# A change to a kernel

A Trainium2 kernel in raw Bass. Each change is traced through the code before it is run; then its result is given, and at the end why.

## The inputs

From the reference program:

~~~python
D_MODEL = 1024
BATCH = 1
SEQ = 256
DEPTH = 1
HEAD_DIM = 64
ROPE_THETA = 500000.0
LN_EPS = 1e-5
NSA_HEADS = 8
NSA_KV_HEADS = 2
CMP_LEN = 32
CMP_STRIDE = 16
CMP_HIDDEN = 128
SEL_BLOCK = 64
SEL_COUNT = 16
WINDOW = 512
NSA_Q_CHUNK = 64
FORCE_BONUS = 1e4
DSA_HEADS = 4
IDX_HEADS = 8
IDX_DIM = 32
DSA_TOPK_MAX = 256
DSA_Q_CHUNK = 128
MEM_HEADS = 4
MEM_LEN = 256
PEER_HEADS = 8
PEER_N_KEYS = 128
PEER_KEY_DIM = 256
PEER_TOPK = 16
PEER_CHUNK = 128
PEER_N_EXPERTS = PEER_N_KEYS * PEER_N_KEYS
DEEPNORM_ALPHA = (2.0 * DEPTH) ** 0.25
DEEPNORM_BETA = (8.0 * DEPTH) ** -0.25
IN_SPLITS = (
    NSA_HEADS * HEAD_DIM,
    6 * NSA_KV_HEADS * HEAD_DIM,
    3 * NSA_HEADS,
    DSA_HEADS * HEAD_DIM,
    2 * HEAD_DIM,
    IDX_HEADS * IDX_DIM,
    IDX_DIM,
    IDX_HEADS,
    MEM_HEADS * HEAD_DIM,
)
IN_WIDTH = sum(IN_SPLITS)
kernel_name = 'hybrid_nsa_dsa_mem_peer_deepnorm'
_drawn_inputs = setup_inputs
def setup_inputs(seed: int = 0) -> dict:
    key = jax.random.key(seed)
    ks = jax.random.split(key, 24)
    f32 = jnp.float32
    d = HEAD_DIM
    nrm = lambda k, shape, s: jax.random.normal(k, shape, f32) * s
    x = nrm(ks[0], (BATCH, SEQ, D_MODEL), 1.0)
    mem = nrm(ks[1], (BATCH, MEM_LEN, D_MODEL), 1.0)
    start = jax.random.randint(ks[2], (BATCH, 1), 0, 2048)
    positions = (start + jnp.arange(SEQ)[None, :]).astype(jnp.int32)
    half = PEER_KEY_DIM // 2
    return {
        'x': x,
        'mem': mem,
        'positions': positions,
        'w_in': nrm(ks[3], (DEPTH, D_MODEL, IN_WIDTH), D_MODEL ** -0.5),
        'nsa_pe_k': nrm(ks[4], (DEPTH, CMP_LEN, d), 0.1),
        'nsa_pe_v': nrm(ks[5], (DEPTH, CMP_LEN, d), 0.1),
        'nsa_cmp_w1_k': nrm(ks[6], (DEPTH, CMP_LEN * d, CMP_HIDDEN), (CMP_LEN * d) ** -0.5),
        'nsa_cmp_w2_k': nrm(ks[7], (DEPTH, CMP_HIDDEN, d), CMP_HIDDEN ** -0.5),
        'nsa_cmp_w1_v': nrm(ks[8], (DEPTH, CMP_LEN * d, CMP_HIDDEN), (CMP_LEN * d) ** -0.5),
        'nsa_cmp_w2_v': nrm(ks[9], (DEPTH, CMP_HIDDEN, d), CMP_HIDDEN ** -0.5),
        'w_mem_kv': nrm(ks[10], (DEPTH, D_MODEL, 2 * MEM_HEADS * d), D_MODEL ** -0.5),
        'w_out': nrm(ks[11], (DEPTH, D_MODEL, D_MODEL), D_MODEL ** -0.5 * DEEPNORM_BETA),
        'ln1_g': 1.0 + nrm(ks[12], (DEPTH, D_MODEL), 0.02),
        'ln1_b': nrm(ks[13], (DEPTH, D_MODEL), 0.02),
        'peer_w_query': nrm(ks[14], (DEPTH, D_MODEL, PEER_HEADS * PEER_KEY_DIM), D_MODEL ** -0.5),
        'peer_sub_keys_1': nrm(ks[15], (DEPTH, PEER_N_KEYS, half), half ** -0.5),
        'peer_sub_keys_2': nrm(ks[16], (DEPTH, PEER_N_KEYS, half), half ** -0.5),
        'peer_u': nrm(ks[17], (DEPTH, PEER_N_EXPERTS, D_MODEL), D_MODEL ** -0.5),
        'peer_v': nrm(ks[18], (DEPTH, PEER_N_EXPERTS, D_MODEL), DEEPNORM_BETA),
        'ln2_g': 1.0 + nrm(ks[19], (DEPTH, D_MODEL), 0.02),
        'ln2_b': nrm(ks[20], (DEPTH, D_MODEL), 0.02),
    }
def setup_inputs(seed=0):
    import zlib
    import numpy as np
    out = dict(_drawn_inputs(seed))
    spreads = {}
    factors = {'nsa_pe_k': 6.483, 'ln2_g': 2.842, 'ln2_b': 2.949}
    for name, (base, spread) in spreads.items():
        noise = np.random.default_rng([zlib.crc32(name.encode()), seed]).standard_normal(out[name].shape)
        drawn = base * np.exp(spread * noise) if base else spread * noise
        out[name] = jnp.asarray(drawn.astype(out[name].dtype))
    for name, factor in factors.items():
        out[name] = (out[name] * factor).astype(out[name].dtype)
    return out
~~~

## The kernel

This version passes the check below. Parts that the changes do not touch are left out, as marked.

~~~python
from contextlib import ExitStack
from itertools import chain
import numpy as np
import concourse.bass as bass
import concourse.mybir as mybir
F32 = mybir.dt.float32
F32R = mybir.dt.float32r
I32 = mybir.dt.int32
U32 = mybir.dt.uint32
ALU = mybir.AluOpType
ACT = mybir.ActivationFunctionType
AX_X = mybir.AxisListType.X
P = 128
D = 1024
S = 256
T = S // P
KD = D // P
HD = 64
SCALE = HD ** -0.5
# ... lines 20 to 26 left out
NK = 128
TK = 16
ALPHA = 2.0 ** 0.25
# ... lines 30 to 33 left out
PI_IN = 3.1415925
N0 = 41
NROUTE = 36
NTURN = 37
GN = S // 4
UR, UH = 5, 3
VR, VH = 8, 4
GB = 3
DVE_PAIR, ACT_PAIR = (0, 1), (2, 3)
POOL_FIRST = (2, 3)
# ... lines 44 to 49 stand in the diff
C_VC, C_VS, C_VW, C_VD, C_GATE, C_IW = 1504, 1632, 1760, 1888, 1952, 1976
C_ALL = 1984
N64 = 19
N32 = 9
CHUNKS = [(0, 512), (512, 512), (1024, 512), (1536, C_ALL - 1536)]
PROJ = [(0, 0), (1, 0), (0, 1), (0, 2), (0, 3), (1, 1), (1, 2), (1, 3)]
DONE = [5, 8]
NQ, KS, KW, DQ, KDD, IQ, IK, KC, VC = 0, 4, 5, 6, 8, 9, 11, 12, 14
SLOTS = 16
HK = TK // 2
# ... lines 60 to 73 left out
K_IOTA, K_ID, K_TRI, K_CB, K_FREQ = 0, 128, 256, 512, 512 + T * NC
K_ALL = K_FREQ + 12
def constants():
# ... lines 77 to 84 left out
    for at, half in ((0, 8), (8, 4)):
        c[:, K_FREQ + at:K_FREQ + at + half] = (500000.0 ** (-np.arange(half) / half)).astype(np.float32)
# ... lines 87 to 101 left out
A_RING = KD * D
# ... lines 103 to 126 left out
def peer_layer_kernel(nc, x, xT, memT, positions, w_tok, w_memq, w_memk, w_memv, w1k, w1v, w2k, w2v, peT,
                      w_out, ln1, wq, subk, uT, pv, ln2, consts, out):
    with ExitStack() as ctx:
        def sb(name, shape, dt=F32):
            return ctx.enter_context(nc.sbuf_tensor(name, shape, dt))
        def sem(name):
            return ctx.enter_context(nc.semaphore(name))
# ... lines 134 to 142 left out
        xs = sb("xs", [P, T, D])
# ... lines 144 to 152 left out
        lnst = sb("lnst", [P, T, 8])
        pos_i = sb("pos_i", [P, T], I32)
        ps = ctx.enter_context(nc.psum_tensor("ps", [P, 8, 512], F32))
        def ar(at, n):
            return arena[:, at:at + n]
# ... lines 158 to 190 left out
        w_t = ar(A_WIN, KD * C_ALL).rearrange("p (k n) -> p k n", k=KD)
# ... lines 192 to 198 left out
        w_mq = ar(A_WMQ, KD * 256).rearrange("p (k n) -> p k n", k=KD)
        w_o = ar(A_WOUT, KD * D).rearrange("p (k n) -> p k n", k=KD)
        ring = ar(A_RING, RING * 1024).rearrange("p (b n) -> p b n", b=RING)
        h = ar(A_H, T * C_ALL).rearrange("p (t n) -> p t n", t=T)
        mq = ar(A_MQ, 1536).rearrange("p (a b s) -> p a b s", a=3, b=2)
# ... lines 204 to 207 left out
        sc = [(rawf[:, 2048:4096] if t == 0 else ar(A_S1, 2048)).rearrange("p (b n) -> p b n", b=2 * PH)
# ... lines 209 to 215 left out
        rt = ar(A_RT, 960)
        flat = ar(A_RT, 960).rearrange("p (a l g b) -> p a l g b", a=2, l=LP, g=2)
        TT = ar(A_TT, SLOTS * S).rearrange("p (s t) -> p s t", s=SLOTS)
        xb = [ar(A_X, 512), ar(A_X + 512, 512), ar(A_X2, 512)]
        PT = ar(A_PT, 1024).rearrange("p (b n) -> p b n", b=2)
        rl = [ar(A_PT, 1024).rearrange("p (i a s) -> p i a s", i=4, a=2),
              ar(A_RING + 5 * 1024, 2048).rearrange("p (i a s) -> p i a s", i=4, a=2)]
        ocs = [oh[:, 1 - t, :, :, :].rearrange("p a b c -> p (a b c)") for t in range(T)]
        ghk = ar(A_CX, 32)
        ghv = ar(A_CX + 32, 256).rearrange("p (g j b) -> p g j b", g=2, j=4)
        vbd = ar(A_CX + 288, 512).rearrange("p (g j n) -> p g j n", g=2, j=4)
        pc = ar(A_CX + 800, 120).rearrange("p (h b) -> p h b", h=8)
        pcp = ar(A_CX + 920, 256).rearrange("p (h b) -> p h b", h=8)
        pcT = ar(A_CX + 1176, 512).rearrange("p (t g s) -> p t g s", t=T, g=2)
        score = xs[:, 1, 0:512].rearrange("p (t s) -> p t s", t=T)
        dbias = xs[:, 1, 512:1024].rearrange("p (t s) -> p t s", t=T)
        top8 = gcoef[:, 0:8]
        x1T = [ar(A_XT0, 1024).rearrange("p (k t) -> p k t", k=KD), ar(A_XT1, 1024).rearrange("p (k t) -> p k t", k=KD)]
        V = ar(A_V, 512).rearrange("p (t b k) -> p t b k", t=T, b=2 * PH)
        IX = ar(A_V + 512, 512).bitcast(U32).rearrange("p (t b k) -> p t b k", t=T, b=2 * PH)
        IF = ar(A_R, 256).rearrange("p (b k) -> p b k", b=2 * PH)
        cand = ar(A_R + 256, PH * NCAND).rearrange("p (h c) -> p h c", h=PH)
        cande = ar(A_R + 656, PH * NCAND).rearrange("p (h c) -> p h c", h=PH)
        tv = ar(A_R + 1056, 128).rearrange("p (h k) -> p h k", h=PH)
        ti = ar(A_R + 1184, 128).bitcast(U32).rearrange("p (h k) -> p h k", h=PH)
        tf = ar(A_R + 1312, 128).rearrange("p (h k) -> p h k", h=PH)
        gs = ar(A_R + 1440, 16)
        ex = ar(A_EX, 768).rearrange("p (t a s) -> p t a s", t=T, a=3)
        te = ar(A_EX + 768, 256).rearrange("p (t h k) -> p t h k", t=T, h=PH)
        eq = [ar(A_EQ, PH * HK * NLEAD), ar(A_EQ + PH * HK * NLEAD, PH * HK * NCAND)]
        assert A_END <= A_WMQ
        G = arena[:, :].rearrange("p (c t) -> p c t", c=NK)
        ln2_sb = ar(0, 2048).rearrange("p (a n) -> p a n", a=2)
# ... lines 249 to 254 stand in the diff
        l_first = [sem(f"l_first{k}") for k in range(KD // 2)]
        l_second = [sem(f"l_second{k}") for k in range(KD // 2)]
        l_w1, l_w2, l_wo, l_ln1 = sem("l_w1"), sem("l_w2"), sem("l_wo"), sem("l_ln1")
        l_ring = [sem(f"l_ring{b}") for b in range(RING)]
        l_sk, l_ln2 = sem("l_sk"), sem("l_ln2")
        warm_zero = sem("warm_zero")
        pe_proj, h_saved = sem("pe_proj"), sem("h_saved")
        x_hi, x_lo, wt_hi, wt_lo = sem("x_hi"), sem("x_lo"), sem("wt_hi"), sem("wt_lo")
        pe_memp, mem_saved = sem("pe_memp"), sem("mem_saved")
        dve_chain = sem("dve_chain")
# ... lines 265 to 281 left out
        pe_rT, rT_saved = sem("pe_rT"), sem("rT_saved")
        table_ready = sem("table_ready")
        pool_first, pool_hot = sem("pool_first"), sem("pool_hot")
        act_dist = sem("act_dist")
        act_lows, act_hot = sem("act_lows"), sem("act_hot")
        dve_hot, pe_g = sem("dve_hot"), sem("pe_g")
        low_saved = sem("low_saved")
        u_in = [sem(f"u_in{b}") for b in range(UR)]
        v_in = [sem(f"v_in{b}") for b in range(VR)]
        u_hi, u_lo, v_hi, v_lo = sem("u_hi"), sem("u_lo"), sem("v_hi"), sem("v_lo")
# ... lines 292 to 297 stand in the diff
        def sums(u):
            t, k, g, heads = UNITS[u]
            c = {"sel": 4 * g, "win": 8 + 4 * g, "dsa": 16, "mem": 20}[k]
            return [gden[:, t, c + j:c + j + 1] for j in heads]
        def last_of(t, k):
            return max(u for u in range(NU) if UNITS[u][0] == t and UNITS[u][1] == k)
        def nth(*event):
            return TURNS.index(event)
        def gate_banks(g):
            return slice(2 + 2 * (g % GB), 4 + 2 * (g % GB))
# ... lines 308 to 321 left out
        def _(sp):
            for k in range(0, KD, 2):
                sp.dma_start(xT_sb[:, k:k + 2, :], xT[:, k:k + 2, :]).then_inc(l_first[k // 2], 16)
                sp.dma_start(w_t[:, k:k + 2, 0:512], w_tok[:, k:k + 2, 0:512]).then_inc(l_first[k // 2], 16)
            for k in range(0, KD, 2):
                sp.dma_start(w_t[:, k:k + 2, 512:1024], w_tok[:, k:k + 2, 512:1024]).then_inc(l_second[k // 2], 16)
            for n, (c0, w) in list(enumerate(CHUNKS))[2:]:
                sp.dma_start(w_t[:, :, c0:c0 + w], w_tok[:, :, c0:c0 + w]).then_inc(l_w[n], 16)
            sp.dma_start(memT_sb, memT).then_inc(l_mT, 16)
            sp.wait_ge(pe_proj, T * len(CHUNKS) - 2)
            sp.dma_start(w_mk, w_memk).then_inc(l_wmk, 16)
            sp.dma_start(w_mv, w_memv).then_inc(l_wmv, 16)
            sp.wait_ge(pe_proj, T * len(CHUNKS) - 1)
            sp.dma_start(w1[:, 0], w1k).then_inc(l_w1, 16)
            sp.dma_start(w1[:, 1], w1v).then_inc(l_w1, 16)
            sp.wait_ge(pe_proj, T * len(CHUNKS))
            sp.dma_start(w_mq, w_memq).then_inc(l_wmq, 16)
            sp.dma_start(xs[:, 0, :], x[:, 0, :]).then_inc(l_x, 16)
            sp.dma_start(w_o, w_out).then_inc(l_wo, 16)
            def load_query(j):
                if j >= RING:
                    sp.wait_ge(pe_q, j - RING + 1)
                sp.dma_start(ring[:, j % RING, :], wq[j % (2 * PH)]).then_inc(l_ring[j % RING], 16)
            def load_u(c):
                if c >= UR:
                    sp.wait_ge(pe_h, c - UR + 1)
                sp.dma_start(u_raw(c), uT[c]).then_inc(u_in[c % UR], 16)
            for j in range(RING - 2):
                load_query(j)
            sp.wait_ge(pe_hid, 2)
            sp.dma_start(ln_sb, ln1.partition_broadcast(P)).then_inc(l_ln1, 16)
            sp.wait_ge(idx_read, 16)
            for j in range(RING - 2, RING):
                load_query(j)
            sp.wait_ge(neg_ready, last_of(1, "dsa") + 1)
            sp.dma_start(xs[:, 1, :], x[:, 1, :]).then_inc(l_x, 16)
            for j in range(RING, 22):
                load_query(j)
            sp.wait_ge(pe_mix, 2 * T)
            sp.wait_ge(x1_ready, 2)
# ... lines 362 to 365 left out
            sp.wait_ge(topped, 1)
# ... lines 367 to 369 left out
                load_query(j)
            for c in range(UR, NK):
                load_u(c)
            for c in range(NK):
                if c == 0:
                    sp.wait_ge(pe_g, GN)
                elif c == 2:
                    sp.wait_ge(pre_gated, GN)
                elif 4 <= c < VR:
                    sp.wait_ge(pe_h, (NK - 2, NK - 1, NK, NK - 4)[c - 4])
# ... lines 380 to 391 stand in the diff
            pool.dma_start(pos_i[:, :], positions).then_inc(l_pos, 16)
            pool.dma_start(pe_sb, peT).then_inc(l_pe, 16)
            pool.dma_start(w2k_sb, w2k).then_inc(l_w2, 16)
            pool.dma_start(w2v_sb, w2v).then_inc(l_w2, 16)
            pool.dma_start(subk_sb, subk).then_inc(l_sk, 16)
            def onehots(g):
                if g >= 2:
                    pool.wait_ge(pe_g, g - 1)
                for q in POOL_FIRST:
                    ins = nc.gpsimd.tensor_scalar(pair[:, g % 2, q, 1, :], iota, tbl[:, 4 * g + q, 0:1], None, ALU.is_equal)
                    if q == POOL_FIRST[-1]:
                        ins.then_inc(pool_first, 1)
                for q in [q for q in range(4) if q not in ACT_HOT[g % len(ACT_HOT)]]:
                    ins = nc.gpsimd.tensor_scalar(hot2[:, g % 2, q, :], iota, tbl[:, 4 * g + q, 1:2], None, ALU.is_equal)
                ins.then_inc(pool_hot, 1)
            pool.wait_ge(table_ready, 1)
            for g in range(GN):
# ... lines 409 to 414 stand in the diff
                return nc.tensor.matmul(o, lhsT, rhs, start=start, stop=stop, skip_group_check=True)
            def advance(work, n):
                for _ in range(n):
                    next(work, None)
            def project_first():
                for k in range(KD):
                    if k % 2 == 0:
                        pe.wait_ge(l_first[k // 2], 32)
                    for t in range(T):
                        last = mm(ps[:, 4 + t, :], xT_sb[:, k, t * P:(t + 1) * P], w_t[:, k, 0:512], k == 0, k == KD - 1)
                        if k == KD - 1:
                            last.then_inc(pe_proj, 1)
            def project(i0, i1):
                for i in range(i0, i1):
                    t, n = PROJ[i]
                    c0, w = CHUNKS[n]
# ... lines 431 to 437 left out
                    for k in range(KD):
# ... lines 439 to 441 left out
                        ts = slice(t * P, (t + 1) * P)
                        products = ((xT_hi[:, k, ts], w_hi[n][:, k, :]), (xT_lo[:, k, ts], w_hi[n][:, k, :]),
                                    (xT_hi[:, k, ts], w_lo[:, k, c0:c0 + w]))
# ... lines 445 to 479 left out
            def turn_tokens():
                pe.wait_ge(l_const, 16)
                pe.wait_ge(roped, 1)
                for s, (kind, c0) in enumerate(src):
                    a = h[:, 0, c0:c0 + P] if kind == "h" else dup[:, c0:c0 + P]
# ... lines 485 to 487 left out
            def turn_later(q):
# ... lines 489 to 492 left out
                for s, (kind, c0) in list(enumerate(src))[4 * q:4 * q + 4]:
                    a = h[:, 1, c0:c0 + P] if kind == "h" else dup[:, c0:c0 + P]
                    last = nc.tensor.transpose(ps[:, 3, (s % 4) * P:(s % 4 + 1) * P], a, ident)
                last.then_inc(pe_tr, 1)
            def index_scores():
                pe.wait_ge(tr_saved, 4)
                for i in range(IDX_H):
                    r = slice(32 * (i % 4), 32 * (i % 4) + 32)
# ... lines 501 to 503 left out
            def index_later(part):
# ... lines 505 to 508 left out
                for a in range(2):
                    for i in (2 * part, 2 * part + 1):
                        r = slice(32 * i, 32 * i + 32)
# ... lines 512 to 552 left out
            def scores(u0):
                jobs = []
                for u in (u0, u0 + 1):
# ... lines 556 to 569 left out
                    for i, j in enumerate(heads):
                        if k in ("sel", "win"):
                            r = slice(64 * g, 64 * g + 64)
                            ops = (TT[r, NQ + j, q0:q1], TT[r, KS if k == "sel" else KW, 0:w])
                        elif k == "dsa":
                            r = slice(64 * (j % 2), 64 * (j % 2) + 64)
                            ops = (TT[r, DQ + j // 2, q0:q1], TT[r, KDD, 0:w])
                        else:
                            r = slice(64 * (j % 2), 64 * (j % 2) + 64)
# ... lines 579 to 592 left out
            def outputs(u):
# ... lines 594 to 602 left out
                for i, j in enumerate(heads):
                    for b in range(nb):
# ... lines 605 to 614 left out
                        else:
                            c0 = (0 if k == "dsa" else S) + j * HD
                            o = ps[:, 7, c0:c0 + HD]
# ... lines 618 to 631 left out
            def mix(t):
# ... lines 633 to 638 left out
                for part in parts:
                    pe.wait_ge(pT_saved, nth("o", t, part) + 1)
                    for half in range(2):
                        for k in range(4 * part, 4 * part + 4):
                            first, final = (part, k % 4) == (parts[0], 0), (part, k % 4) == (parts[1], 3)
                            last = mm(ps[:, 4 * (1 - t) + half, :], oT[t][:, k * P:(k + 1) * P],
                                      w_o[:, k, half * 512:(half + 1) * 512], first, final)
# ... lines 646 to 648 left out
            def turn_x1(t):
# ... lines 650 to 653 left out
                for part in range(2):
                    for i in range(4):
                        last = nc.tensor.transpose(ps[:, 6 + part, i * P:(i + 1) * P],
                                                   xs[:, t, (4 * part + i) * P:(4 * part + i + 1) * P], ident)
# ... lines 658 to 801 left out
            def expert_in(c):
# ... lines 803 to 805 left out
                for k in range(KD):
                    ks = slice(k * P, (k + 1) * P)
# ... lines 808 to 818 left out
            def gates(g):
# ... lines 820 to 822 left out
                if g >= GB:
                    pe.wait_ge(pre_gated, g - GB + 1)
# ... lines 825 to 830 left out
            for c in range(NK):
                if c == NTURN:
                    turn_routes()
                for g in range(GN):
                    if GROUP_AT[g] == c:
                        gates(g)
                expert_in(c)
            def expert_out(c):
                pe.wait_ge(v_lo, c + 1)
                pe.wait_ge(a_lo, c + 1)
                vh, vl = hi[:, v_hi_slot(c), :], lo[:, v_slot(c), :]
                for t in range(T):
# ... lines 843 to 851 stand in the diff
                for c in range(NK - NT, NK):
                    pe.wait_ge(v_lo, c + 1)
                    pe.wait_ge(a_lo, c + 1)
                    vh, vl, at_ = hi[:, v_hi_slot(c), :], lo[:, v_slot(c), :], a_tail[:, c - NK + NT, :, t * P:(t + 1) * P]
                    for m, (part, v) in enumerate(((0, vh), (0, vl), (1, vh))):
                        for half in halves:
                            last = mm(ps[:, 4 + 2 * t + half, :], at_[:, part, :], v[:, half * 512:(half + 1) * 512],
                                      False, c == NK - 1 and m == 2)
                last.then_inc(pe_tail, 1)
        @block.scalar
        def _(act):
# ... lines 863 to 865 left out
            def save_projection(t, n):
                c0, w = CHUNKS[n]
                i = PROJ.index((t, n))
                act.wait_ge(pe_proj, i + 1)
                nc.scalar.copy(h[:, t, c0:c0 + w], ps[:, 4 + i % 2, 0:w]).then_inc(h_saved, 1)
                if n == len(CHUNKS) - 1:
                    nc.scalar.activation(gate[:, t, :, :].rearrange("p h b -> p (h b)"),
                                         ps[:, 4 + i % 2, C_GATE - 1536:C_GATE - 1536 + 24], ACT.Exp, scale=-1.0
# ... lines 874 to 902 left out
            def cmp_exp(t):
                act.wait_ge(cx_ready, t + 1)
                nc.scalar.activation(pc, pc, ACT.Exp, scale=SCALE).then_inc(cx_exp, 1)
# ... lines 906 to 909 left out
            def exps(u):
# ... lines 911 to 913 left out
                for i in range(len(heads)):
                    c = 4 * (u % 4) + i
                    o = xb[u % 3][:, i * w:(i + 1) * w]
                    ins = nc.scalar.activation(o, ps[:, u % 2, i * w:(i + 1) * w] if k == "mem" else o, ACT.Exp,
                                               bias=gneg[:, c:c + 1], scale=SCALE, accum_out=sums(u)[i])
# ... lines 919 to 929 left out
            def root(t):
                act.wait_ge(var1, t + 1)
                nc.scalar.activation(lnst[:, t, 4:5], mean1[:, t, 1:2], ACT.Sqrt, bias=lnst[:, t, 7:8]).then_inc(root1, 1)
# ... lines 933 to 952 left out
            def split_tokens(t):
                if t == 0:
                    for half in l_first:
                        act.wait_ge(half, 32)
                ts = slice(t * P, (t + 1) * P)
                nc.scalar.copy(xT_hi[:, :, ts], xT_sb[:, :, ts]).then_inc(x_hi, 1)
            def split_chunk(n):
                c0, w = CHUNKS[n]
                if n > 1:
                    act.wait_ge(l_w[n], 16)
                for k in range(0, KD, 2):
                    if n == 1:
                        act.wait_ge(l_second[k // 2], 16)
                    nc.scalar.copy(w_hi[n][:, k:k + 2, :], w_t[:, k:k + 2, c0:c0 + w]).then_inc(wt_hi, 1)
# ... lines 967 to 1049 left out
            root(0)
            save_x1_turn(0)
            for j in range(4 * PH):
                if j == 2:
                    root(1)
# ... lines 1055 to 1079 left out
            def pairs(g):
# ... lines 1081 to 1086 left out
                for o, code in hots:
                    nc.scalar.activation(o, iota, ACT.Abs, scale=-1.0, bias=code).then_inc(act_dist, 1)
                act.wait_ge(pool_first, g + 1)
                for q in ACT_PAIR:
                    nc.scalar.activation(pair[:, g % 2, q, 0, :], pair[:, g % 2, q, 1, :].bitcast(F32), ACT.Copy,
                                         scale=tbl[:, 4 * g + q, 2:3]).then_inc(act_lows, 1)
                for n, (o, code) in enumerate(hots):
                    act.wait_ge(act_dist, before + n + 1)
                    nc.scalar.activation(o, o.bitcast(F32), ACT.Relu, scale=-1.0, bias=1.0)
                for n, q in enumerate(ACT_PAIR):
                    act.wait_ge(act_lows, len(ACT_PAIR) * g + n + 1)
                    ins = nc.scalar.activation(pair[:, g % 2, q, 1, :], pair[:, g % 2, q, 1, :].bitcast(F32), ACT.Copy,
                                               scale=tbl[:, 4 * g + q, 3:4])
                ins.then_inc(act_hot, 1)
            def save_low(g):
                act.wait_ge(pe_g, g + 1)
                if g >= 2:
# ... lines 1104 to 1109 stand in the diff
                    act.wait_ge(pe_h, NK - 3 + c)
                else:
                    act.wait_ge(pe_y, c - VH + 1)
                nc.scalar.copy(hi[:, v_hi_slot(c), :], raw[:, v_slot(c), :]).then_inc(v_hi, 1)
            for c in range(NK):
                gelu(c)
                if c + UH == NROUTE - 1:
                    route_exp()
                if c == NTURN - 1:
                    save_routes()
                if c == NTURN:
                    pairs(0)
                for g in range(GN):
                    if GROUP_AT[g] == c + 1:
                        save_low(g)
                for g in range(1, GN):
                    if GROUP_AT[g] == c + 2:
                        pairs(g)
                if c + UH < NK:
# ... lines 1129 to 1134 stand in the diff
                    nc.scalar.activation(lnst[:, 0, 6:7], lnst[:, 0, 4:5], ACT.Sqrt)
# ... lines 1136 to 1141 stand in the diff
            count = [0]
            def did(ins):
                count[0] += 1
                ins.then_inc(dve_chain, 1)
            def settle():
                dve.wait_ge(dve_chain, count[0])
            v.memset(xb[0], 0.0).then_inc(warm_zero, 1)
            dve.wait_ge(l_const, 16)
            dve.wait_ge(l_pos, 16)
            did(v.tensor_copy(posf, pos_i[:, :]))
            settle()
            for t in range(T):
                did(v.tensor_scalar(ang[:, t, :], kc[:, K_FREQ:K_FREQ + 12], posf[:, t:t + 1], None, ALU.mult))
            settle()
            did(v.tensor_scalar(turns, ang, 1.0 / (2 * np.pi), MAGIC, ALU.mult, ALU.add))
            settle()
            did(v.tensor_scalar(turns, turns, -MAGIC, None, ALU.add))
            settle()
            for part in TWO_PI:
                did(v.scalar_tensor_tensor(out=ang, in0=turns, scalar=-part, in1=ang, op0=ALU.mult, op1=ALU.add))
# ... lines 1162 to 1165 left out
            did(v.tensor_scalar(ang, ang, float(np.float32(np.pi / 2)), None, ALU.add))
            settle()
            did(v.scalar_tensor_tensor(out=ang, in0=sinv, scalar=float(np.float32(-2 * np.pi)), in1=ang,
                                       op0=ALU.mult, op1=ALU.add))
# ... lines 1170 to 1172 left out
            v.tensor_scalar(turns, turns, 0.0, None, ALU.add).then_inc(ang_ready, 1)
# ... lines 1174 to 1177 left out
            did(v.memset(lnst[:, :, 7:8], EPS))
            settle()
            v.memset(ghk, 0.0).then_inc(pad_zero, 1)
            def rest_tokens(t):
                dve.wait_ge(x_hi, t + 1)
                ts = slice(t * P, (t + 1) * P)
                v.tensor_tensor(xT_lo[:, :, ts], xT_sb[:, :, ts], xT_hi[:, :, ts].bitcast(F32), ALU.subtract).then_inc(x_lo, 1)
            def rest_chunk(n):
                c0, w = CHUNKS[n]
                for k in range(0, KD, 2):
                    dve.wait_ge(wt_hi, 4 * (n - 1) + k // 2 + 1)
                    v.tensor_tensor(w_lo[:, k:k + 2, c0:c0 + w], w_t[:, k:k + 2, c0:c0 + w],
                                    w_hi[n][:, k:k + 2, :].bitcast(F32), ALU.subtract).then_inc(wt_lo, 1)
# ... lines 1191 to 1194 left out
            def rope(t):
                dve.wait_ge(h_saved, DONE[t])
                jobs = []
                for c0, heads, hd, f0, r0 in ((0, N64, HD, 0, 0), (C_IQ, N32, IDX_D, 8, 608)):
                    half = hd // 8
                    hv = h[:, t, c0:c0 + heads * hd].rearrange("p (h d) -> p h d", h=heads)
                    x1, x2 = hv[:, :, 0:half], hv[:, :, half:2 * half]
                    cs = cosv[:, t, f0:f0 + half].unsqueeze(1).to_broadcast([P, heads, half])
                    sn = sinv[:, t, f0:f0 + half].unsqueeze(1).to_broadcast([P, heads, half])
                    n = heads * half
                    tmp = [rt[:, r0 + m * n:r0 + (m + 1) * n].rearrange("p (h d) -> p h d", h=heads)
                           for m in range(4)]
                    did(v.tensor_tensor(tmp[0], x1, cs, ALU.mult))
                    did(v.tensor_tensor(tmp[1], x2, sn, ALU.mult))
                    did(v.tensor_tensor(tmp[2], x2, cs, ALU.mult))
                    did(v.tensor_tensor(tmp[3], x1, sn, ALU.mult))
                    jobs.append((x1, x2, tmp))
                settle()
                for x1, x2, tmp in jobs:
                    did(v.tensor_tensor(x1, tmp[0], tmp[1], ALU.subtract))
                    did(v.tensor_tensor(x2, tmp[2], tmp[3], ALU.add))
# ... lines 1216 to 1218 left out
                for d0, c0, g, n, w in ((0, C_KD, 1, 2, HD), (128, C_IK, 1, 4, IDX_D), (256, C_KC, 2, 2, HD),
                                        (512, C_VC, 2, 2, HD)):
                    for gg in range(g):
                        o = dup[:, d0 + gg * n * w:d0 + (gg + 1) * n * w].rearrange("p (n w) -> p n w", n=n)
                        did(v.tensor_copy(o, h[:, t, c0 + gg * w:c0 + (gg + 1) * w].unsqueeze(1)
                                          .to_broadcast([P, n, w])))
                settle()
                v.tensor_scalar(iw[:, t, :], h[:, t, C_IW:C_IW + IDX_H], (IDX_H * IDX_D) ** -0.5, None, ALU.mult
# ... lines 1227 to 1230 left out
                did(v.tensor_scalar(gt, gt, 1.0, None, ALU.add))
                settle()
                did(v.reciprocal(gt, gt))
            def index_sum(t):
                w = width(t, "idx")
                tri = kc[:, K_TRI + S - w:K_TRI + S]
                for n, i in enumerate((0, 4, 1, 5, 2, 6, 3, 7)):
# ... lines 1238 to 1240 left out
                    v.scalar_tensor_tensor(out=score[:, t, 0:w], in0=rl[t][:, i % 4, i // 4, :],
                                           scalar=iw[:, t, i:i + 1], in1=tri if n == 0 else score[:, t, 0:w],
                                           op0=ALU.mult, op1=ALU.add).then_inc(idx_read, 1)
# ... lines 1244 to 1250 left out
            def index_bias(t):
                w = width(t, "idx")
                did(v.tensor_scalar(dbias[:, t, 0:w], score[:, t, 0:w], TAKEN, NEG, ALU.not_equal, ALU.mult))
                settle()
                did(v.tensor_tensor(dbias[:, t, 0:w], dbias[:, t, 0:w], kc[:, K_TRI + S - w:K_TRI + S], ALU.add))
                settle()
            def compress_input():
                dve.wait_ge(l_pe, 16)
                dve.wait_ge(tr_saved, 8)
                for a in range(2):
                    s0 = KC if a == 0 else VC
                    for g in range(2):
                        src = bass.AP(TT.tensor, TT[:, s0 + g, :].offset, [list(TT.ap[0]), [2, LP], [CMP_STRIDE, NC]])
                        ins = v.tensor_tensor(flat[:, a, :, g, :], src,
                                              pe_sb[:, a, :].unsqueeze(2).to_broadcast([P, LP, NC]), ALU.add)
                    ins.then_inc(flat_ready, 1)
            def compress_save():
# ... lines 1268 to 1270 left out
                for g in range(2):
                    for j in range(4):
                        r = slice(32 * j, 32 * j + 32)
                        ins = v.tensor_copy(vbd[r, g, j, :], ps[r, 3, 128 + g * HD:128 + (g + 1) * HD])
                ins.then_inc(kv_saved, 1)
            def cmp_shift(t):
# ... lines 1277 to 1279 left out
                for g in range(2):
                    did(v.tensor_tensor(pc[:, 4 * g:4 * g + 4, :], s[:, g, :, 0:NC], cb, ALU.add))
# ... lines 1282 to 1286 left out
                v.tensor_tensor(pc, pc, cmax.unsqueeze(2).to_broadcast([P, 8, NC]), ALU.subtract
                                ).then_inc(cx_ready, 1)
            def cmp_probs(t):
                dve.wait_ge(cx_exp, t + 1)
                did(v.tensor_reduce(cmax, pc, AX_X, ALU.add))
# ... lines 1292 to 1294 left out
                did(v.reciprocal(cmax, cmax))
                settle()
                did(v.tensor_tensor(cmax, cmax, gate[:, t, :, 0], ALU.mult))
# ... lines 1298 to 1300 left out
                v.tensor_tensor(pcp[:, :, 0:NC], pc, cmax.unsqueeze(2).to_broadcast([P, 8, NC]), ALU.mult
                                ).then_inc(cp_ready, 1)
            def maxima(u):
# ... lines 1304 to 1308 left out
                c = slice(4 * (u % 4), 4 * (u % 4) + len(heads))
                if k == "mem":
                    did(v.tensor_reduce(gmax[:, c], ps[:, u % 2, :].rearrange("p (h s) -> p h s", h=2), AX_X, ALU.max))
                else:
                    bias = dbias[:, t, 0:w] if k == "dsa" else kc[:, K_TRI + S - w:K_TRI + S]
                    for i in range(len(heads)):
                        did(v.tensor_tensor_reduce(out=xb[u % 3][:, i * w:(i + 1) * w], in0=ps[:, u % 2, i * w:(i + 1) * w],
                                                   in1=bias, scale=1.0, scalar=TAKEN, op0=ALU.add, op1=ALU.max,
                                                   accum_out=gmax[:, 4 * (u % 4) + i:4 * (u % 4) + i + 1]))
                settle()
                v.tensor_scalar(gneg[:, c], gmax[:, c], -SCALE, None, ALU.mult).then_inc(neg_ready, 1)
            def weights(t, k):
                dve.wait_ge(exp_done, last_of(t, k) + 1)
                c = {"sel": slice(0, 8), "win": slice(8, 16), "mem": slice(16, 24)}[k]
                did(v.reciprocal(grec[:, t, c], gden[:, t, c]))
                settle()
                if k != "mem":
                    did(v.tensor_tensor(grec[:, t, c], grec[:, t, c], gate[:, t, :, 1 if k == "sel" else 2], ALU.mult))
                    settle()
            def scale_selected(t):
# ... lines 1329 to 1331 left out
                v.tensor_tensor(ocs[t][:, 0:512].rearrange("p (h d) -> p h d", h=8),
                                ps[:, 6, :].rearrange("p (h d) -> p h d", h=8),
                                grec[:, t, 0:8].unsqueeze(2).to_broadcast([P, 8, HD]), ALU.mult).then_inc(nsa_scaled, 1)
            def add_window(t):
                dve.wait_ge(pe_pv, last_of(t, "win") + 1)
                dve.wait_ge(nsa_scaled, 2 * t + 1)
                for hh in range(8):
                    cs = slice(hh * HD, (hh + 1) * HD)
                    ins = v.scalar_tensor_tensor(out=ocs[t][:, cs], in0=ps[:, 6, cs], scalar=grec[:, t, 8 + hh:9 + hh],
                                                 in1=ocs[t][:, cs], op0=ALU.mult, op1=ALU.add)
                ins.then_inc(nsa_scaled, 1)
            def add_compressed(t):
                dve.wait_ge(nsa_scaled, 2 * t + 2)
                dve.wait_ge(pe_co, t + 1)
                v.tensor_tensor(ocs[t][:, 0:512], ps[:, 3, :], ocs[t][:, 0:512], ALU.add).then_inc(cmp_added, 1)
                dve.wait_ge(cmp_added, t + 1)
            def scale_pair(t):
                dve.wait_ge(pe_pv, last_of(t, "mem") + 1)
                v.tensor_tensor(ocs[t][:, 512:1024].rearrange("p (h d) -> p h d", h=8),
                                ps[:, 7, :].rearrange("p (h d) -> p h d", h=8),
                                grec[:, t, 16:24].unsqueeze(2).to_broadcast([P, 8, HD]), ALU.mult).then_inc(pair_scaled, 1)
            def norm_sum(t):
                for half in range(2):
                    cs = slice(half * 512, (half + 1) * 512)
                    dve.wait_ge(pe_mix, 2 * t + half + 1)
                    did(v.scalar_tensor_tensor(out=xs[:, t, cs], in0=xs[:, t, cs], scalar=ALPHA,
                                               in1=ps[:, 4 * (1 - t) + half, :], op0=ALU.mult, op1=ALU.add))
                    settle()
                    did(v.bn_stats(bnst1[:, t, half, :], xs[:, t, cs]))
                settle()
                v.bn_aggr(mean1[:, t, :], bnst1[:, t, :, :]).then_inc(var1, 1)
            def norm_centre(t):
                dve.wait_ge(var1, t + 1)
                for half in range(2):
                    cs = slice(half * 512, (half + 1) * 512)
                    did(v.scalar_tensor_tensor(out=xs[:, t, cs], in0=xs[:, t, cs], scalar=mean1[:, t, 0:1],
                                               in1=ln_sb[:, 0, cs], op0=ALU.subtract, op1=ALU.mult))
            def norm_scale(t):
                dve.wait_ge(root1, t + 1)
                did(v.reciprocal(lnst[:, t, 5:6], lnst[:, t, 4:5]))
                settle()
                for half in range(2):
                    cs = slice(half * 512, (half + 1) * 512)
                    ins = v.scalar_tensor_tensor(out=xs[:, t, cs], in0=xs[:, t, cs], scalar=lnst[:, t, 5:6],
                                                 in1=ln_sb[:, 1, cs], op0=ALU.mult, op1=ALU.add)
                ins.then_inc(x1_ready, 1)
            def split_x1(t):
# ... lines 1379 to 1382 left out
                v.tensor_tensor(a[:, :, 1, :], x1T[t], a[:, :, 0, :].bitcast(F32), ALU.subtract).then_inc(x1_split, 1)
            filled = [0]
            def fill(n=1):
                for _ in range(n):
                    c = filled[0]
                    dve.wait_ge(u_hi, c + 1)
                    v.tensor_tensor(u_rest_of(c), u_raw(c), hi[:, c % UH, :].bitcast(F32), ALU.subtract).then_inc(u_lo, 1)
# ... lines 1390 to 1486 left out
            def route(t):
# ... lines 1488 to 1493 left out
                did(v.tensor_scalar(i1, i1, float(NK), None, ALU.mult))
                settle()
                for r0, r, c0, c1, at0 in RUNS:
                    c = c1 - c0
                    sl = slice(at0, at0 + r * c)
                    for o, a1, a2 in ((cand, v1, v2), (cande, i1, i2)):
                        did(v.tensor_tensor(o[:, :, sl].rearrange("p h (r c) -> p h r c", r=r),
                                            a1[:, :, r0:r0 + r].unsqueeze(3).to_broadcast([P, PH, r, c]),
                                            a2[:, :, c0:c1].unsqueeze(2).to_broadcast([P, PH, r, c]), ALU.add))
# ... lines 1503 to 1506 left out
                v.tensor_tensor(te[:, t], tv, tv[:, :, 0:1].to_broadcast([P, PH, TK]), ALU.subtract).then_inc(g_shift, 1)
                did(v.tensor_copy(tf, ti))
                settle()
                for part, h0, h1 in ((0, 0, PH), (1, 0, PH // 2), (1, PH // 2, PH)):
# ... lines 1511 to 1519 left out
                    did(v.tensor_tensor(eqh, eqh, cande[:, h0:h1, 0:n].unsqueeze(2).to_broadcast([P, nh, HK, n]), ALU.mult))
# ... lines 1521 to 1523 left out
                    did(v.tensor_reduce(tfp, eqh, AX_X, ALU.add))
# ... lines 1525 to 1527 left out
                did(v.tensor_scalar(ex[:, t, 0, :], tfl, 1.0 / NK, -(NK - 1) / (2.0 * NK), ALU.mult, ALU.add))
                settle()
                did(v.tensor_scalar(ex[:, t, 0, :], ex[:, t, 0, :], MAGIC, None, ALU.add))
                settle()
                did(v.tensor_scalar(ex[:, t, 0, :], ex[:, t, 0, :], -MAGIC, None, ALU.add))
                settle()
                did(v.scalar_tensor_tensor(out=ex[:, t, 1, :], in0=ex[:, t, 0, :], scalar=-float(NK), in1=tfl,
                                           op0=ALU.mult, op1=ALU.add))
# ... lines 1536 to 1542 left out
            v.tensor_scalar(lnst[:, 0, 6:7], lnst[:, 0, 7:8], 0.0, None, ALU.add).then_inc(topped, 1)
# ... lines 1544 to 1547 left out
            for t in range(T):
                dve.wait_ge(g_exp, t + 1)
                did(v.tensor_reduce(gs[:, 0:PH], te[:, t], AX_X, ALU.add))
                settle()
                did(v.reciprocal(gs[:, PH:2 * PH], gs[:, 0:PH]))
                settle()
                v.tensor_tensor(ex[:, t, 2, :].rearrange("p (h k) -> p h k", h=PH), te[:, t],
                                gs[:, PH:2 * PH].unsqueeze(2).to_broadcast([P, PH, TK]), ALU.mult
                                ).then_inc(route_ready, 1)
            def tables():
# ... lines 1558 to 1560 left out
                v.tensor_tensor(tbl[:, :, 2], tbl[:, :, 2], tbl[:, :, 3], ALU.subtract).then_inc(table_ready, 1)
                dve.wait_ge(table_ready, 1)
            def onehots(g):
                if g >= 2:
                    dve.wait_ge(pe_g, g - 1)
                for q in DVE_PAIR:
                    for part in range(2):
                        ins = v.tensor_scalar(pair[:, g % 2, q, part, :], iota, tbl[:, 4 * g + q, 0:1],
                                              tbl[:, 4 * g + q, 2 + part:3 + part], ALU.is_equal, ALU.mult)
                ins.then_inc(dve_hot, 1)
            def gate_group(g):
# ... lines 1572 to 1576 left out
                did(v.tensor_tensor(both_low[:, 0:k, :], high[:, 0:k, :], both_low[:, 0:k, :], ALU.add))
                v.tensor_tensor(a[:, k:NK, :], high[:, k:NK, :], both_low[:, k:NK, :], ALU.add)
                settle()
                dve.wait_ge(gelu_done, k)
                v.tensor_tensor(a[:, 0:k, :], both_low[:, 0:k, :], a[:, 0:k, :], ALU.mult).then_inc(pre_gated, 1)
            def block_gate(c):
                n = gated_by(c)
                dve.wait_ge(gelu_done, c + 1)
                dve.wait_ge(pre_gated, n // 4)
                a = arena[:, c * S:c * S + n]
                v.tensor_tensor(a, gel[:, c % 2, 0:n], a, ALU.mult).then_inc(gated, 1)
# ... lines 1588 to 1595 left out
            def v_rest(c):
                dve.wait_ge(v_hi, c + 1)
                v.tensor_tensor(lo[:, v_slot(c), :], raw[:, v_slot(c), :], hi[:, v_hi_slot(c), :].bitcast(F32),
                                ALU.subtract).then_inc(v_lo, 1)
            def a_split(c):
                if c == 0:
                    dve.wait_ge(pre_gated, GN)
                if c >= N0:
                    dve.wait_ge(gated, c - N0 + 1)
                if 2 <= c < NK - NT:
                    dve.wait_ge(pe_y, c - 1)
                a = arena[:, c * S:(c + 1) * S]
                o = ahl[:, c % 2, :, :] if c < NK - NT else a_tail[:, c - NK + NT, :, :]
                v.tensor_copy(o[:, 0, :], a).then_inc(a_hi, 1)
                dve.wait_ge(a_hi, c + 1)
                v.tensor_tensor(o[:, 1, :], a, o[:, 0, :].bitcast(F32), ALU.subtract).then_inc(a_lo, 1)
            for c in range(N0, NK + 1):
                if filled[0] < NK:
                    fill()
                for g in range(1, GN):
                    if GROUP_AT[g] == c + 1:
                        onehots(g)
                for g in range(GN):
                    if GROUP_AT[g] == c:
                        gate_group(g)
                if c > N0:
                    block_gate(c - 1)
                if NK - 2 <= c < NK:
                    a_split(c - NK + 2)
                    v_rest(c - NK + 2)
            for c in range(2, NK):
                a_split(c)
# ... lines 1628 to 1654 stand in the diff
    a = {k: np.ascontiguousarray(v) for k, v in inputs.items()}
    def rows(w):
        return np.ascontiguousarray(w.reshape(-1, P, w.shape[-1]).transpose(1, 0, 2))
    w = a["w_in"][0]
    ends = np.cumsum([512, 768, 24, 256, 128, 256, 32, 8, 256])
    nq, kv, gt, dq, dkv, iq, ik, iwt, mqw = np.split(w, ends[:-1], axis=1)
    nq = nq.reshape(D, 2, 4, HD).transpose(0, 2, 1, 3).reshape(D, 512)
    kv = kv.reshape(D, 6, 128)
    tok = np.concatenate([nq, kv[:, 0], kv[:, 2], kv[:, 4], dq, dkv[:, :HD], iq, ik,
                          kv[:, 1], kv[:, 3], kv[:, 5], dkv[:, HD:], gt, iwt], axis=1)
# ... lines 1665 to 1669 left out
    arrays = {
# ... lines 1671 to 1677 left out
        "wq": np.ascontiguousarray(wq.reshape(KD, P, 2 * PH, P).transpose(2, 1, 0, 3)).reshape(2 * PH, P, D),
        "subk": np.ascontiguousarray(np.stack([a["peer_sub_keys_1"][0].T, a["peer_sub_keys_2"][0].T], axis=1)),
        "uT": np.ascontiguousarray(a["peer_u"][0].reshape(NK, P, KD, P).transpose(0, 3, 2, 1)).reshape(NK, P, D),
        "pv": a["peer_v"][0].reshape(NK, P, D),
# ... lines 1682 to 1687 left out
    out = nc.dram_tensor("out", [S, D], F32, kind="ExternalOutput").ap()
    peer_layer_kernel(nc, out=out, **args)
    r = _run(nc, [{f"in_{n}": np.ascontiguousarray(v) for n, v in arrays.items()}], core_ids=[0])
    return r.results[0]["out"].reshape(1, S, D)
~~~

## The check

Each version is built for the chip and then run in the instruction-level simulator with its race detector on. The run must end, and the outputs must be finite and agree with the reference within bounds. A version can fail by a data race, a semaphore race, a deadlock, NaN or inf, wrong values, a read of memory that it has not written, or a refusal by the build. The simulator fills memory that was never written with NaN and refuses most reads of bytes that still belong to an earlier tile.

## Change 1, to the kernel above

~~~diff
--- before.py
+++ after.py
@@ -44,6 +44,7 @@
 ACT_HOT = ((0,), ())
 GROUP_AT = [N0 + g * 21 // 16 for g in range(GN)]
 NT = 4
+LAST = 768
 MAGIC = 1.5 * 2 ** 23
 C_NQ, C_KC, C_KS, C_KW, C_DQ, C_KD = 0, 512, 640, 768, 896, 1152
 C_IQ, C_IK = 1216, 1472
@@ -249,6 +250,7 @@
         a_tail = nc.alloc_sbuf_tensor_at("a_tail", [P, NT, 2, S], F32R, offset=slab_at - 4 * (A_ALL - 2048))
         bnst = ar(4096, T * 12).rearrange("p (t a n) -> p t a n", t=T, a=2)
         mean2 = ar(4096 + 12 * T, T * 2).rearrange("p (t n) -> p t n", t=T)
+        last_cols = ar(4352, D - LAST)
         l_const, l_pos, l_pe, l_x = sem("l_const"), sem("l_pos"), sem("l_pe"), sem("l_x")
         l_mT, l_wmk, l_wmv, l_wmq = (sem(n) for n in ("l_mT", "l_wmk", "l_wmv", "l_wmq"))
         l_w = [sem(f"l_wtok{n}") for n in range(len(CHUNKS))]
@@ -292,6 +294,8 @@
         pe_h, gelu_done, pre_gated, gated = sem("pe_h"), sem("gelu_done"), sem("pre_gated"), sem("gated")
         a_hi, a_lo, pe_y = sem("a_hi"), sem("a_lo"), sem("pe_y")
         pe_tail, var2, root2 = sem("pe_tail"), sem("var2"), sem("root2")
+        y_base, shift2, last_scaled, last_times = sem("y_base"), sem("shift2"), sem("last_scaled"), sem("last_times")
+        last_ready = sem("last_ready")
         y_ready, stored = sem("y_ready"), sem("stored")
         def width(t, k):
             return MEM if k == "mem" else P * (t + 1)
@@ -380,12 +384,17 @@
                 elif c >= VR:
                     sp.wait_ge(pe_y, c - VR + 1)
                 sp.dma_start(raw[:, v_slot(c), :], pv[c]).then_inc(v_in[c % VR], 16)
-            for t in range(T):
-                for half in range(2):
-                    cs = slice(half * 512, (half + 1) * 512)
-                    sp.wait_ge(y_ready, 2 * t + half + 1)
-                    sp.dma_start(out[t * P:(t + 1) * P, cs], xs[:, t, cs]).then_inc(stored, 16)
-            sp.wait_ge(stored, 32 * T)
+            for half in range(2):
+                cs = slice(half * 512, (half + 1) * 512)
+                sp.wait_ge(y_ready, half + 1)
+                sp.dma_start(out[0:P, cs], xs[:, 0, cs]).then_inc(stored, 16)
+            for half in range(2):
+                cs = slice(half * LAST // 2, (half + 1) * LAST // 2)
+                sp.wait_ge(y_ready, half + 3)
+                sp.dma_start(out[P:2 * P, cs], xs[:, 1, cs]).then_inc(stored, 16)
+            sp.wait_ge(last_ready, 1)
+            sp.dma_start(out[P:2 * P, LAST:D], xs[:, 1, LAST:D]).then_inc(stored, 16)
+            sp.wait_ge(stored, 80)
         @block.gpsimd
         def _(pool):
             pool.dma_start(kc[:, :], consts).then_inc(l_const, 16)
@@ -409,6 +418,10 @@
                 onehots(g)
             pool.wait_ge(a_lo, KD)
             pool.dma_start(ln2_sb, ln2.partition_broadcast(P)).then_inc(l_ln2, 16)
+            pool.wait_ge(last_scaled, 1)
+            nc.gpsimd.tensor_tensor(last_cols, last_cols, ln2_sb[:, 0, LAST:D], ALU.mult).then_inc(last_times, 1)
+            pool.wait_ge(last_times, 1)
+            nc.gpsimd.tensor_tensor(xs[:, 1, LAST:D], last_cols, ln2_sb[:, 1, LAST:D], ALU.add).then_inc(last_ready, 1)
         @block.tensor
         def _(pe):
             def mm(o, lhsT, rhs, start, stop):
@@ -843,9 +856,9 @@
                     for m, (part, v) in enumerate(((0, vh), (0, vl), (1, vh))):
                         for half in range(2):
                             last = mm(ps[:, 4 + 2 * t + half, :], ahl[:, c % 2, part, t * P:(t + 1) * P],
-                                      v[:, half * 512:(half + 1) * 512], c == 0 and m == 0, c == NK - 1 and m == 2)
+                                      v[:, half * 512:(half + 1) * 512], False, False)
                 last.then_inc(pe_y, 1)
-            pe.wait_ge(pre_gated, GN)
+            pe.wait_ge(y_base, 2 * T)
             for c in range(NK - NT):
                 expert_out(c)
             for t, halves in ((0, (0, 1)), (1, (0,)), (1, (1,))):
@@ -1104,6 +1117,11 @@
                     act.wait_ge(pre_gated, g - 1)
                 nc.scalar.copy(low[:, g % 2], ps[:, gate_banks(g), :].rearrange("p b (q a c) -> p a c (b q)", q=2, a=2)[:, 0]
                                ).then_inc(low_saved, 1)
+            def base_of_sums(t):
+                act.wait_ge(pre_gated, GN)
+                for half in range(2):
+                    nc.scalar.activation(ps[:, 4 + 2 * t + half, :], xs[:, t, half * 512:(half + 1) * 512], ACT.Copy,
+                                         scale=ALPHA).then_inc(y_base, 1)
             def v_split(c):
                 act.wait_ge(v_in[c % VR], (c // VR + 1) * 16)
                 if c < VH:
@@ -1129,6 +1147,8 @@
                     u_split(c + UH)
                 if c >= NK - VH:
                     v_split(c - NK + VH)
+                if c >= NK - T:
+                    base_of_sums(c - NK + T)
             for c in range(VH, NK):
                 v_split(c)
                 if c == NK - 8:
@@ -1136,6 +1156,9 @@
             for t in range(T):
                 act.wait_ge(var2, t + 1)
                 nc.scalar.activation(lnst[:, t, 4:5], mean2[:, t, 1:2], ACT.Sqrt, bias=lnst[:, t, 7:8]).then_inc(root2, 1)
+            act.wait_ge(shift2, 1)
+            nc.scalar.activation(last_cols, ps[:, 7, LAST - 512:512], ACT.Identity, scale=lnst[:, 1, 5:6], bias=lnst[:, 1, 2:3]
+                                 ).then_inc(last_scaled, 1)
         @block.vector
         def _(dve):
             v = nc.vector
@@ -1628,27 +1651,40 @@
                 v_rest(c)
             did(v.memset(lnst[:, :, 7:8], EPS))
             dve.wait_ge(l_ln2, 16)
-            for t in range(T):
+            def spread(t):
                 for half in range(2):
-                    cs = slice(half * 512, (half + 1) * 512)
                     dve.wait_ge(pe_tail, 1 if t == 0 else 2 + half)
-                    did(v.scalar_tensor_tensor(out=xs[:, t, cs], in0=xs[:, t, cs], scalar=ALPHA,
-                                               in1=ps[:, 4 + 2 * t + half, :], op0=ALU.mult, op1=ALU.add))
-                    settle()
-                    did(v.bn_stats(bnst[:, t, half, :], xs[:, t, cs]))
+                    did(v.bn_stats(bnst[:, t, half, :], ps[:, 4 + 2 * t + half, :]))
                 settle()
                 v.bn_aggr(mean2[:, t, :], bnst[:, t, :, :]).then_inc(var2, 1)
                 dve.wait_ge(var2, t + 1)
-                for half in range(2):
-                    cs = slice(half * 512, (half + 1) * 512)
-                    did(v.scalar_tensor_tensor(out=xs[:, t, cs], in0=xs[:, t, cs], scalar=mean2[:, t, 0:1],
-                                               in1=ln2_sb[:, 0, cs], op0=ALU.subtract, op1=ALU.mult))
-                    if half == 0:
-                        dve.wait_ge(root2, t + 1)
-                        did(v.reciprocal(lnst[:, t, 5:6], lnst[:, t, 4:5]))
-                    settle()
-                    v.scalar_tensor_tensor(out=xs[:, t, cs], in0=xs[:, t, cs], scalar=lnst[:, t, 5:6],
-                                           in1=ln2_sb[:, 1, cs], op0=ALU.mult, op1=ALU.add).then_inc(y_ready, 1)
+            def centre(t, c0, c1):
+                did(v.scalar_tensor_tensor(out=xs[:, t, c0:c1],
+                                           in0=ps[:, 4 + 2 * t:6 + 2 * t, :].rearrange("p b n -> p (b n)")[:, c0:c1],
+                                           scalar=mean2[:, t, 0:1], in1=ln2_sb[:, 0, c0:c1], op0=ALU.subtract, op1=ALU.mult))
+            def root(t):
+                dve.wait_ge(root2, t + 1)
+                did(v.reciprocal(lnst[:, t, 5:6], lnst[:, t, 4:5]))
+                settle()
+            def scale_add(t, c0, c1):
+                v.scalar_tensor_tensor(out=xs[:, t, c0:c1], in0=xs[:, t, c0:c1], scalar=lnst[:, t, 5:6],
+                                       in1=ln2_sb[:, 1, c0:c1], op0=ALU.mult, op1=ALU.add).then_inc(y_ready, 1)
+            spread(0)
+            centre(0, 0, 512)
+            root(0)
+            scale_add(0, 0, 512)
+            centre(0, 512, D)
+            settle()
+            scale_add(0, 512, D)
+            spread(1)
+            centre(1, 512, LAST)
+            root(1)
+            v.scalar_tensor_tensor(out=lnst[:, 1, 2:3], in0=mean2[:, 1, 0:1], scalar=-1.0, in1=lnst[:, 1, 5:6],
+                                   op0=ALU.mult, op1=ALU.mult).then_inc(shift2, 1)
+            centre(1, 0, 512)
+            settle()
+            scale_add(1, 0, LAST // 2)
+            scale_add(1, LAST // 2, LAST)
 def kernel(**inputs):
     import concourse.bacc as _bacc
     from concourse.bass_utils import run_bass_kernel_spmd as _run
~~~

### Trace

1. Hunks in order.
- Constant `LAST = 768`.
- `last_cols = ar(4352, 256)`, arena columns 4352 to 4607.
- Five new semaphores.
- SP: the output leaves in five DMAs, and the final wait is `stored` 80.
- Pool: a multiply into `last_cols`, then an add into `xs[:, 1, 768:1024]`.
- PE: `expert_out` passes start False and stop False, and its wait becomes `y_base` 4.
- ACT: `base_of_sums(t)` writes ALPHA*xs into PSUM banks 4 to 7; it is called at c = 126 and 127.
- ACT: at the end, an Identity activation reads bank 7, columns 256 to 511.
- DVE: the final norm reads PSUM directly and is split into `spread`, `centre`, `root` and `scale_add`.

2. Arena space. `ln2_sb` holds columns 0 to 2047. `a_tail` has offset `slab_at - 4 * (A_ALL - 2048)`, which reads as arena columns 2048 to 4095 if the slab follows the arena; those declarations are left out. `bnst` is 4096 to 4119 and `mean2` is 4120 to 4123. `last_cols` at 4352 overlaps none of these. As part of G it is block c = 17, last read by `a_split(17)`. The write follows `shift2`, which DVE issues after `pe_tail`. PE raised `pe_tail` only after `pe.wait_ge(a_lo, c + 1)` up to 128, so block 17 is dead by then.

3. Are banks 4 to 7 free for `base_of_sums`? The last group is g = 63, with GROUP_AT = 41 + 82 = 123. `gate_banks` cycles 2-3, 4-5, 6-7, so 61 uses 4-5, 62 uses 6-7 and 63 uses 2-3. ACT's own `save_low` reads them at c = 122 and before. DVE's reads of `high` precede `pre_gated`, and ACT waits `pre_gated` 64. Banks 4 to 7 are therefore quiet, provided `expert_in` stays in banks 0 and 1; its output lines are left out, but the gate groups rotate through all of 2 to 7 in the same phase.

4. Can that wait hang? ACT stands at c = 126 having done gelu 0 to 126 and u_split up to 127 (at c = 124). DVE needs, for group 63, `gelu_done` k for earlier blocks, `pe_g` 64 and `u_hi` of at most 128; all are issued before ACT's c = 126. `v_split(2)` at c = 126 asks `pe_h` 127, which needs `u_lo` from DVE's fills, supplied by the same u_hi counts. PE waits `y_base` 4 only after `expert_in(127)`, and ACT's c = 127 needs just `pe_h` 128. No cycle appears.

5. Operands of the base. `xs[:, t]` holds x1, written by DVE before `x1_ready`; DVE's later `pre_gated` increments stand behind the x1 work. The write is fp32 to PSUM, one bank each, so it is legal. `y_base` receives 2 per t, 4 in all, matching `2 * T`.

6. Do the matmuls add onto the base? The Trainium skill's PSUM page says ScalarE writes leave `has_written` alone; a matmul without `first_mm` adds where the bit is set and overwrites where it is clear. The bits of banks 4-5 come from group 61 and those of 6-7 from group 62. `save_low` reads `p b (q a c)` with q = 2 and a = 2, so a bank holds two tokens of 256 columns, and all 512 columns are written. Question: does each token's matmul pass start True? If so, the second clears the bank's bits and sets only its own 256 columns. The base would then be lost in columns 0 to 255 of each bank, giving wrong values. If only the first in a bank has start, all 512 bits stay set. The deciding lines, 825 to 830, are left out. Printed accumulations such as `mix` use start once per bank. This stays open.

7. Within the sums, c = 0 with m = 0 formerly started the group. Now every product adds, c = 0 to 123 in `expert_out` and 124 to 127 in the tail, where False already stood and stop comes at c = 127, m = 2. With set bits the result is ALPHA*x1 + y, the old quantity.

8. Tail and banks. `pe_tail` is 1 after banks 4 and 5, 2 after bank 6, 3 after bank 7. `spread(0)` reads 4 and 5 at count 1; `spread(1)` reads 6 at 2 and 7 at 3. While PE writes 6 or 7, DVE reads other banks. `bn_stats` takes 512 columns, as before. `centre` has one PSUM input and one SBUF input; `centre(1, 512, 768)` falls in bank 7.

9. ACT against DVE on bank 7. `root(1)` ends with `settle()`, which covers the preceding `centre(1, 512, 768)`. `shift2` is issued after it, and ACT waits for it. DVE then reads bank 6 in `centre(1, 0, 512)` while ACT reads bank 7, so no collision arises.

10. Values. `lnst[:, 1, 2:3]` = -mean * r, with r settled. ACT gives r*y - mean*r, Pool multiplies by gamma and adds beta, which equals the DVE route. Slot 2 has no other printed use. The EPS memset is covered by the settle in `spread(0)` before `var2`.

11. DVE read-after-write. For t = 0, `centre` is settled in `root(0)` before `scale_add`; the second half has its own settle. For t = 1, columns 0 to 511 are settled after `centre(1, 0, 512)` and 512 to 767 in `root(1)`. `scale_add(1, 384, 768)` thus reads finished data.

12. Pool. It never waits on `l_ln2` itself, but DVE does before `spread(0)`, and `shift2` then `last_scaled` carry that on. All operands are SBUF, so the no-PSUM rule holds. The add waits `last_times` 1. Its output columns 768 to 1023 are no longer written by DVE, and ACT's read of them ended before `y_base`.

13. SP. `y_ready` rises to 4, in order from DVE: columns 0-511 and 512-1023 of t = 0, then 0-383 and 384-767 of t = 1. The slices `half * LAST // 2` give 0, 384, 768. Five DMAs give 80, and every output column is stored.

14. Weighing: ordering, banks, addresses and counts all close. The riskiest access is the first start-False matmul onto the ACT-written base. The wait `pe.wait_ge(y_base, 2 * T)` closes its order, while its bit state hangs on unseen gate flags. Nothing printed clears a bit after the full-width gate writes, so the forecast is a pass, with wrong values as the chief alternative.

Verdict before the run: it passes the check (chance of passing: 66 in 100).

### Result

The version passed the check.

## Why change 1 passed

A near version failed with a data race:

~~~text
PsumBankConflict: PSUM bank conflict (core 0): Activation READ(ps) and the earlier DVE READ(ps) both use PSUM bank 7, partitions 0-31, and nothing orders them: the earlier instruction is DVE instruction #1713 and engine Activation is only synchronized with DVE instructions through #1712.
[cut]
~~~

From that version to this one:

~~~diff
--- before.py
+++ after.py
@@ -1678,9 +1678,9 @@
             scale_add(0, 512, D)
             spread(1)
-            centre(1, 0, LAST // 3)
+            centre(1, 512, LAST)
             root(1)
             v.scalar_tensor_tensor(out=lnst[:, 1, 2:3], in0=mean2[:, 1, 0:1], scalar=-1.0, in1=lnst[:, 1, 5:6],
                                    op0=ALU.mult, op1=ALU.mult).then_inc(shift2, 1)
-            centre(1, LAST // 3, LAST)
+            centre(1, 0, 512)
             settle()
             scale_add(1, 0, LAST // 2)
~~~

The easiest place to break was PSUM bank 7, which two engines read in the tail. ACT reads it through `ps[:, 7, LAST - 512:512]` after `act.wait_ge(shift2, 1)`. DVE's own bank 7 columns, 512 to 767, are read by `centre(1, 512, LAST)`. That call precedes `root(1)`, whose `settle()` ends before the instruction that increments `shift2`. What DVE issues afterwards, `centre(1, 0, 512)`, reads bank 6 alone.

The near version had `centre(1, 0, LAST // 3)` first, then `centre(1, LAST // 3, LAST)` after `shift2`. The latter covers columns 256 to 767 and so crosses into bank 7. The message's DVE #1713 is likely that read. Activation is synchronized "through #1712", likely the `shift2` instruction.

The columns differ (ACT 768 to 1023, DVE 512 to 767), yet the bank is the same. The rule comes from the message and from the Trainium skill's PSUM page: two engines on one bank and quadrant collide, read against read included, even on disjoint columns. By that page the near version would risk the collision error and wrong data on the chip; not run.

For the base written by ACT, `pe.wait_ge(y_base, 2 * T)` gives the order, and products that all pass start False add onto it where the written-bits are set.

The trace in hindsight. The forecast was right. Step 9 decided it: it names bank 7, the `settle()` in `root(1)` and bank 6 for the later read. The near version had the same `settle()`, but its bank 7 read came after it and after `shift2`.

One slip, in step 4: "ACT's c = 127 needs just `pe_h` 128". `v_split(3)` also waits `v_in[3]` at 16, and SP issues that load only past `pre_gated` 64; this adds no cycle.

Step 6 left open whether gate matmuls leave the bits of banks 4 to 7 set; the pass settles that for the simulator only. Steps 2, 3 and 6 rested on left-out lines: the slab layout, the banks of `expert_in` and the gate start flags.

To carry over. When ACT is given a direct PSUM read beside DVE's, list by bank, not by column, every DVE PSUM access issued after the increment ACT waits on, and check that a column range such as 256 to 767 does not cross into ACT's bank.
